# A change to a kernel

A Trainium2 kernel in Tile. Each change is traced through the code before it is run; then its result is given, and at the end why.

## The inputs

From the reference program:

~~~python
D_MODEL = 1024
BATCH = 1
SEQ = 256
DEPTH = 2
CHUNK = 64
MEM_LEN = 256
HEAD_GROUP = 64
A_WIDTH = 384
B_WIDTH = 320
C_WIDTH = 320
MIX_WIDTH = A_WIDTH + B_WIDTH + C_WIDTH
N_MIX_GROUPS = MIX_WIDTH // HEAD_GROUP
C_GROUPS = C_WIDTH // HEAD_GROUP
A_KERNEL = 31
B_KERNEL = 3
GMLP_BLOCK = 128
PROJ_WIDTH = 2 * A_WIDTH + 3 * B_WIDTH + 2 * C_WIDTH
X_HEADS = 4
X_HEAD_DIM = D_MODEL // X_HEADS
D_FF = 2816
N_EXPERTS = 8
TOP_K = 2
D_EXPERT = 3584
N_DENSE = (DEPTH + 1) // 2
N_MOE = DEPTH // 2
EPS = 1e-6
kernel_name = "hybrid_conv_gmlp_moe_encoder"
_drawn_inputs = setup_inputs
def setup_inputs(seed: int = 0) -> dict:
    key = jax.random.key(seed)
    ks = jax.random.split(key, 32)
    f32 = jnp.float32
    def nrm(k, shape, scale):
        return jax.random.normal(k, shape, f32) * scale
    def gain(k, shape):
        return 1.0 + 0.02 * jax.random.normal(k, shape, f32)
    return {
        "x": nrm(ks[0], (BATCH, SEQ, D_MODEL), 1.0),
        "mem": nrm(ks[1], (BATCH, MEM_LEN, D_MODEL), 1.0),
        "norm_mix_g": gain(ks[2], (DEPTH, D_MODEL)),
        "w_in": nrm(ks[3], (DEPTH, D_MODEL, PROJ_WIDTH), D_MODEL ** -0.5),
        "conv_a_w": nrm(ks[4], (DEPTH, A_KERNEL, A_WIDTH), A_KERNEL ** -0.5),
        "conv_a_b": nrm(ks[5], (DEPTH, A_WIDTH), 0.02),
        "ln_a_g": gain(ks[6], (DEPTH, A_WIDTH)),
        "ln_a_b": nrm(ks[7], (DEPTH, A_WIDTH), 0.02),
        "conv_b_w": nrm(ks[8], (DEPTH, B_KERNEL, B_WIDTH), B_KERNEL ** -0.5),
        "ln_c_g": gain(ks[9], (DEPTH, C_WIDTH)),
        "ln_c_b": nrm(ks[10], (DEPTH, C_WIDTH), 0.02),
        "gmlp_ws": nrm(ks[11], (DEPTH, C_GROUPS, GMLP_BLOCK, GMLP_BLOCK), GMLP_BLOCK ** -0.5),
        "gmlp_b": 1.0 + nrm(ks[12], (DEPTH, C_GROUPS, GMLP_BLOCK), 0.1),
        "mix_out_g": gain(ks[13], (DEPTH, MIX_WIDTH)),
        "w_mix_out": nrm(ks[14], (DEPTH, MIX_WIDTH, D_MODEL), MIX_WIDTH ** -0.5),
        "norm_x_g": gain(ks[15], (DEPTH, D_MODEL)),
        "norm_mem_g": gain(ks[16], (DEPTH, D_MODEL)),
        "w_xq": nrm(ks[17], (DEPTH, D_MODEL, D_MODEL), D_MODEL ** -0.5),
        "w_xkv": nrm(ks[18], (DEPTH, D_MODEL, 2 * D_MODEL), D_MODEL ** -0.5),
        "w_xo": nrm(ks[19], (DEPTH, D_MODEL, D_MODEL), D_MODEL ** -0.5),
        "norm_ffn_g": gain(ks[20], (DEPTH, D_MODEL)),
        "ffn_w_gate": nrm(ks[21], (N_DENSE, D_MODEL, D_FF), D_MODEL ** -0.5),
        "ffn_w_up": nrm(ks[22], (N_DENSE, D_MODEL, D_FF), D_MODEL ** -0.5),
        "ffn_w_down": nrm(ks[23], (N_DENSE, D_FF, D_MODEL), D_FF ** -0.5),
        "moe_router": nrm(ks[24], (N_MOE, D_MODEL, N_EXPERTS), D_MODEL ** -0.5),
        "moe_w_gate": nrm(ks[25], (N_MOE, N_EXPERTS, D_MODEL, D_EXPERT), D_MODEL ** -0.5),
        "moe_w_up": nrm(ks[26], (N_MOE, N_EXPERTS, D_MODEL, D_EXPERT), D_MODEL ** -0.5),
        "moe_w_down": nrm(ks[27], (N_MOE, N_EXPERTS, D_EXPERT, D_MODEL), D_EXPERT ** -0.5),
        "norm_final_g": gain(ks[28], (D_MODEL,)),
    }
def setup_inputs(seed=0):
    import zlib
    import numpy as np
    out = dict(_drawn_inputs(seed))
    spreads = {}
    factors = {'ln_c_g': 3.771,
     'ln_c_b': 3.247,
     'norm_x_g': 8.0,
     'norm_mem_g': 3.846,
     'norm_final_g': 7.483,
     'norm_ffn_g': 3.169}
    for name, (base, spread) in spreads.items():
        noise = np.random.default_rng([zlib.crc32(name.encode()), seed]).standard_normal(out[name].shape)
        drawn = base * np.exp(spread * noise) if base else spread * noise
        out[name] = __import__('jax').numpy.asarray(drawn.astype(out[name].dtype))
    for name, factor in factors.items():
        out[name] = (out[name] * factor).astype(out[name].dtype)
    return out
~~~

## The kernel

This version passes the check below. Parts that the changes do not touch are left out, as marked.

~~~python
import contextlib
import numpy as np
import concourse.bass as bass
from concourse import mybir
F32 = mybir.dt.float32
F32R = mybir.dt.float32r
BF16 = mybir.dt.bfloat16
I32 = mybir.dt.int32
AF = mybir.ActivationFunctionType
OP = mybir.AluOpType
AX = mybir.AxisListType
SP_ = mybir.EngineType.SP
P = 128
D = 1024
S = 256
NT = S // P
KC = D // P
AW, BW, CW = 384, 320, 320
AK, BK = 31, 3
HEADS = 4
FF = 2816
NE = 8
FE = 3584
EPS = 1e-6
RSQRT_SEED = 1597463007.0
C_MIX, C_X, C_MEM, C_FFN, C_OUT = 0, 8, 16, 24, 32
C_AW, C_AB, C_BW, C_GB = 40, 133, 136, 145
NCC = 150
KORD = [6, 7, 4, 5, 3, 0, 1, 2]
ORDER = ["L 13 s b k a 4 k 5 k m 8 g 11 r k k 41 k 68 k 30 x t k 183 v1000 v8 33",
         "7 b s a k k k 4 m g 23 k k r k 42 k 86 v 31 t 14 v4 66"]
TAPS = [(3, 4, 1), (3, 4, 2)]
SCALE_A = [1, 1]
ATTEND = ["q0 q1 S0 q2 S1 T0 q3 O0 T1 S2 S3 O1.T2.T3.O2.O3.",
          "q0 q1 S0 q2 T0 S1 q3 T1 O0 S2 S3 O1..T2 T3.O2 O3.."]
# ... lines 36 to 45 stand in the diff
NJ = FE // 512
SMALL_BUFS = 24
def trunk(tc, x, xt_in, mem, mt_in, wa, wb, wc, wl0, wk1, wl1, wff, wmoe, cc, tk, moec, ident_d, gfin, out):
    nc = tc.nc
    PE, ACT, DVE, POOL = nc.tensor, nc.scalar, nc.vector, nc.gpsimd
    with contextlib.ExitStack() as c:
        c.enter_context(tc.manual_schedule())
# ... lines 53 to 59 stand in the diff
        def nm(s):
            n_[0] += 1
            return f"{s}{n_[0]}"
        def R(shape, dt=F32, s="r"):
            return rp.tile(shape, dt, name=nm(s), tag="r")
        def M(shape, dt=F32, s="m"):
            return mp.tile(shape, dt, name=nm(s), tag="m")
        def T(shape, dt=F32):
            return sp.tile(shape, dt, name=nm("t"), tag="t")
        def mm(s="mm"):
            return pp.tile([P, 512], F32, name=nm(s), tag="mm")
        h = [cp.tile([P, D], F32, name=f"h{t}") for t in range(NT)]
        ident = cp.tile([P, P], F32, name="ident")
        cct = cp.tile([P, 2 * NCC], F32, name="cct")
        warm = sp.tile([P, 1], F32, name="warm", tag="t")
        nc.gpsimd.memset(warm, 0.0)
        def table(f):
            ACT.activation(warm, warm, f)
        table(AF.Sigmoid)
        xraw = R([P, KC, S], s="xr")
        def load_first():
            nc.sync.dma_start(out=cct, in_=cc)
            for k0, k1 in ((0, 2), (2, 4), (4, 8)):
                nc.sync.dma_start(out=xraw[:, k0:k1], in_=xt_in[:, k0:k1])
        def load_rest():
            nc.sync.dma_start(out=h[0], in_=x[0:P, :])
            nc.sync.dma_start(out=h[1], in_=x[P:S, :])
            nc.sync.dma_start(out=ident, in_=ident_d)
        def col(l, i, n=1):
            return cct[:, l * NCC + i:l * NCC + i + n]
        bg = []
        def pop(n):
            while n and bg:
                q = bg.pop(0)
                q.pop(0)()
                if q:
                    bg.append(q)
                n -= 1
        class Stream:
            def __init__(self, srcs, ahead):
                self.src = srcs
                self.parts = [(i, j, w, f) for i, (_, w, full) in enumerate(srcs) for j, f in enumerate(full)]
                self.ahead = ahead
                self.raw, self.split, self.nd, self.ns, self.i = {}, {}, 0, 0, 0
                self.tiles = {}
                self.wide = False
            def dma(self, upto, then=None):
                while self.nd < min(upto, len(self.src)):
                    a, w, full = self.src[self.nd]
                    n = len(full)
                    r = R([P, n * w], s="w")
                    if callable(a):
                        a = a()
                    if self.nd:
                        nc.sync.dma_start(out=r, in_=a)
                    else:
                        for j in range(n):
                            nc.sync.dma_start(out=r[:, j * w:(j + 1) * w], in_=a[:, j * w:(j + 1) * w])
                            if then and j == 0:
                                then()
                    self.raw[self.nd] = r
                    self.nd += 1
            def do_split(self):
                c, j, w, full = self.parts[self.ns]
                self.dma(c + 1)
                if full:
                    self.split[self.ns] = self.raw[c][:, j * w:(j + 1) * w]
                    self.ns += 1
                    self.dma(c + self.ahead)
# ... lines 129 to 136 stand in the diff
                r = self.raw[c][:, ws]
                ACT.activation(hi[:, ws], r, AF.Copy)
                DVE.tensor_tensor(lo[:, ws], r, hi[:, ws].bitcast(F32), op=OP.subtract)
                for i in range(j, j + m):
                    ws = slice(i * w, (i + 1) * w)
                    self.split[self.ns] = hi[:, ws], lo[:, ws]
                    self.ns += 1
                self.dma(c + self.ahead)
# ... lines 145 to 152 stand in the diff
            def many(self, n):
                return [self.get(held=j) for j in range(n)]
        def mm3(ps, ah, al, bh, bl, start, stop):
            PE.matmul(ps, ah, bh, start=start, stop=False)
            PE.matmul(ps, ah, bl, start=False, stop=False)
            PE.matmul(ps, al, bh, start=False, stop=stop)
        def tok(t):
            return slice(t * P, (t + 1) * P)
        def rsqrt(v, n):
            y, vh = T([P, n]), T([P, n])
            DVE.tensor_scalar(y.bitcast(I32), v.bitcast(I32), -0.5, RSQRT_SEED, op0=OP.mult, op1=OP.add)
            DVE.tensor_scalar(vh, v, -0.5, None, op0=OP.mult)
            a = T([P, n])
            for _ in range(3):
                pop(1)
                if n <= 2:
                    for j in range(n):
                        yj = y[:, j:j + 1]
                        DVE.scalar_tensor_tensor(a[:, j:j + 1], yj, yj, vh[:, j:j + 1], op0=OP.mult, op1=OP.mult)
                else:
                    DVE.tensor_tensor(a, y, y, op=OP.mult)
                    DVE.tensor_tensor(a, a, vh, op=OP.mult)
                pop(1)
                DVE.scalar_tensor_tensor(y, a, 1.5, y, op0=OP.add, op1=OP.mult)
            return y
        class Rms:
            def __init__(self, src):
                self.src = src
                self.nt = len(src)
                self.ss = T([P, self.nt, 2])
            def sq(self, t, n):
                src = self.src[t][:, n * 512:(n + 1) * 512]
                ACT.activation(M([P, 512], BF16, s="jk"), src, AF.Square, accum_out=self.ss[:, t, n:n + 1])
            def r(self):
                v = T([P, self.nt])
                DVE.tensor_tensor(v, self.ss[:, :, 0], self.ss[:, :, 1], op=OP.add)
                DVE.tensor_scalar(v, v, 1.0 / D, EPS, op0=OP.mult, op1=OP.add)
                return rsqrt(v, self.nt)
            def all(self):
                for t in range(self.nt):
                    for n in range(2):
                        self.sq(t, n)
                return self.r()
        def evict_hl(hi, lo, ps):
            ACT.activation(hi, ps, AF.Copy)
            DVE.tensor_tensor(lo, ps, hi.bitcast(F32), op=OP.subtract)
        def evict_bank(items):
            for hi, lo, ps, g in items:
                ACT.activation(hi, ps, AF.Copy, scale=g)
            for hi, lo, ps, g in items:
                DVE.scalar_tensor_tensor(lo, ps, g, hi.bitcast(F32), op0=OP.mult, op1=OP.subtract)
        class XT:
            def __init__(self, s="xt"):
                self.t = [R([P, 2, 4, S], F32R, s=s) for _ in range(2)]
            def hi(self, k, sl=slice(None)):
                return self.t[k // 4][:, 0, k % 4, sl]
            def lo(self, k, sl=slice(None)):
                return self.t[k // 4][:, 1, k % 4, sl]
        def transpose_in(xt, xs, l, gcol, ks):
            for k0 in range(0, len(ks), 2):
                kk = ks[k0:k0 + 2]
                ps = mm().rearrange("p (k s) -> p k s", k=2)
                for j, k in enumerate(kk):
                    for t in range(NT):
                        PE.transpose(ps[:, j, tok(t)], xs[:, t, k * P:(k + 1) * P], ident)
                evict_bank([(xt.hi(k), xt.lo(k), ps[:, j, :], col(l, gcol + k)) for j, k in enumerate(kk)])
        class Norm:
            def __init__(self, l, gcol, split=True, more=()):
                self.l, self.g, self.split = l, gcol, split
                self.xt = XT() if split else None
                self.xf = None if split else R([P, KC, S], s="xf")
                self.rms = Rms(h + list(more))
            def T(self, t, k0s=(0, 4)):
                for k0 in k0s:
# ... lines 227 to 231 left out
                    if self.split:
                        evict_bank([(self.xt.hi(k, tok(t)), self.xt.lo(k, tok(t)), p_, g) for k, p_, g in src])
# ... lines 234 to 244 left out
            def load(self, raw, k0, k1):
                ks = range(k0, k1)
                gs = [col(self.l, self.g + k) for k in ks]
                for k, g in zip(ks, gs):
                    ACT.activation(self.xt.hi(k), raw[:, k, :], AF.Copy, scale=g)
                for k, g in zip(ks, gs):
                    DVE.scalar_tensor_tensor(self.xt.lo(k), raw[:, k, :], g, self.xt.hi(k).bitcast(F32),
# ... lines 252 to 255 left out
        def proj_cm(st, xt, ps):
            wh, wl = st.get()
            for k in range(KC):
                w = slice(k * P, (k + 1) * P)
                mm3(ps, wh[:, w], wl[:, w], xt.hi(k), xt.lo(k), k == 0, k == KC - 1)
# ... lines 261 to 263 left out
        def out_parts(parts, ks, accs, src, first, last, nxt):
            for t in range(NT):
                for n in range(2):
                    w = slice(n * 512, (n + 1) * 512)
                    for i, k in enumerate(ks):
                        a, b = src(k, t)
                        mm3(accs[t][n], a, b, parts[i][0][:, w], parts[i][1][:, w],
                            first and i == 0, last and i == len(ks) - 1)
                    if last:
# ... lines 273 to 279 left out
        def project_out(st, order, src, nxt, hook):
            accs = banks()
            for i, k in enumerate(order[:-3]):
# ... lines 283 to 285 left out
            out_parts(st.many(3), order[-3:], accs, src, False, True, nxt)
        mct = cp.tile([P, 256], F32, name="mct")
        rb = mct[:, 0:S]
        class MemRms:
            def load(self):
                self.m = R([P, NT, D], s="mem")
# ... lines 292 to 294 left out
            def diag(self, r):
                m = M([P, 3, P], s="dg")
# ... lines 297 to 306 left out
        class KV:
# ... lines 308 to 314 left out
            def keep_load(self, c):
                self.raw = R([P, 2, 1024], s="w")
                nc.sync.dma_start(out=self.raw, in_=wl1[c].rearrange("p (j w) -> p j w", j=2))
            def keep_split(self, c):
                hi, lo = R([P, 2, 1024], F32R, s="khi"), R([P, 2, 1024], F32R, s="klo")
                for j in range(2):
                    ACT.activation(hi[:, j], self.raw[:, j], AF.Copy)
                    DVE.tensor_tensor(lo[:, j], self.raw[:, j], hi[:, j].bitcast(F32), op=OP.subtract)
                    self.kept[2 + 2 * c + j] = hi[:, j], lo[:, j]
            def load(self):
                self.mt = R([P, KC, S], s="mt")
# ... lines 326 to 333 left out
            def k_block(self, st):
# ... lines 335 to 337 left out
                if i % 4 == 0:
                    self.k[hd // 2] = R([P, 2, 2, 2, S], F32R, s="k")
# ... lines 340 to 342 left out
                for k in range(KC):
                    ks = slice(k * P, (k + 1) * P)
                    if type(w) is tuple:
                        mm3(self.kps[:, d, :], w[0][:, ks], w[1][:, ks], self.ms.hi(k), self.ms.lo(k),
# ... lines 347 to 360 left out
            def v_head(self, st, mid=None):
                hd = self.nv
                self.nv += 1
                if hd % 2 == 0:
                    self.v[hd // 2] = R([P, 2, 2, NT, S], F32R, s="v")
                ps = mm().rearrange("p (t s) -> p t s", t=2)
                parts = st.many(2)
                for t in range(NT):
                    for k in range(KC):
                        p_ = parts[k // 4]
                        w = slice((k % 4) * S, (k % 4 + 1) * S)
                        if type(p_) is tuple:
                            mm3(ps[:, t, :], self.ms.hi(k, tok(t)), self.ms.lo(k, tok(t)),
# ... lines 374 to 376 left out
                    if t == 0 and mid:
                        mid()
# ... lines 379 to 384 left out
        def token_group(st, xt, nb, width, per, taps, hooks):
            ps = [[mm("z") for _ in range(nb)] for _ in range(NT)]
            for i in range(KC // per):
                wh, wl = st.get()
                pop(taps)
                for t in range(NT):
                    for b in range(nb):
                        for j in range(per):
                            k = i * per + j
                            w = slice((j * nb + b) * width, (j * nb + b + 1) * width)
                            mm3(ps[t][b][:, 0:width], xt.hi(k, tok(t)), xt.lo(k, tok(t)),
# ... lines 396 to 399 left out
        def mixer(l, st, kv, norm, start):
            xt = norm.xt
            tkt = R([P, 2048], s="tk")
# ... lines 403 to 409 left out
            at, bt = R([P, 2048], s="ca"), R([P, 2048], s="cb")
# ... lines 411 to 426 left out
            def a_block(i, hooks):
                z = token_group(st, xt, 1, 2 * P, 4, TAPS[l][0], hooks)
                g = M([P, NT, P], s="g")
                sg = M([P, NT, P], s="sg")
# ... lines 431 to 452 left out
            y = R([P, NT, D], s="y")
            pr = []
            for t in range(NT):
                cg, p_, b_ = M([P, BW], s="cg"), M([P, BW], s="pr"), y[:, t, AW:AW + BW]
# ... lines 457 to 469 left out
            for t in range(NT):
                v, u = M([P, CW], s="cv"), y[:, t, AW + BW:]
# ... lines 472 to 497 left out
            def group_rms(c0, n, on_act):
# ... lines 499 to 501 left out
                def squares(g0=0, g1=ng):
                    for t in range(NT):
                        q = M([P, (g1 - g0) * 64], s="sq")
                        sq.append(q)
                        if on_act:
                            for g in range(g0, g1):
                                w = slice((g - g0) * 64, (g - g0 + 1) * 64)
                                ACT.activation(q[:, w], y[:, t, c0 + g * 64:c0 + (g + 1) * 64], AF.Square,
                                               accum_out=ss[:, t * ng + g:t * ng + g + 1])
                        else:
                            ACT.activation(q, y[:, t, c0:c0 + n], AF.Square)
                def scale():
# ... lines 514 to 520 left out
                    for t in range(NT):
                        yv = y[:, t, c0:c0 + n].rearrange("p (g c) -> p g c", c=64)
# ... lines 523 to 536 left out
            def c_mix():
                for t in range(NT):
# ... lines 539 to 542 left out
                    m = M([P, CW], s="mx")
# ... lines 544 to 591 left out
            project_out(st, KORD, lambda k, t: (yt.hi(k, tok(t)), yt.lo(k, tok(t))), nxt, hook)
            return nxt
        def attention(l, st, kv, norm, nxt):
# ... lines 595 to 603 left out
            def qproj(hd):
# ... lines 605 to 607 left out
                q[hd] = [M([P, 2, S], F32R, s="q") for _ in range(2)]
                evict_hl(q[hd][0], q[hd][1], ps)
            def scores(hd):
# ... lines 611 to 616 left out
                e = M([P, NT, S], s="p")
# ... lines 618 to 638 left out
            def p_transpose(hd):
# ... lines 640 to 644 left out
                pt[hd] = [M([P, NT, S], F32R, s="pt") for _ in range(2)]
                evict_hl(pt[hd][0], pt[hd][1], ps)
            def values(hd):
# ... lines 648 to 653 left out
                if hd % 2 == 0:
                    o[hd // 2] = R([P, 2, 2, 2, S], F32R, s="o")
# ... lines 656 to 661 left out
            parts = ATTEND[l].split(".")
            def hook(i):
                for w in parts[i].split():
# ... lines 665 to 673 left out
        class Step:
            ahead = before = mid = nxt = half = done = None
        def up(st, s, accs, mid=None):
            np_ = s.w // 128
            per = 1024 // s.w
            def part(i, wh, wl, t):
                for j in range(per):
                    k = i * per + j
                    w = slice(j * s.w, (j + 1) * s.w)
                    a, b = s.x(k, t)
                    mm3(accs[t][:, 0:s.w], a, b, wh[:, w], wl[:, w], k == 0, k == KC - 1)
            if mid:
                parts = st.many(np_)
                for t in range(NT):
                    for i in range(np_):
                        part(i, *parts[i], t)
                        if t == 0 and i == np_ // 2 - 1:
                            mid()
            else:
                for i in range(np_):
                    w = st.get()
                    for t in range(NT):
                        part(i, *w, t)
        def act_T(s):
            s.ah, s.al = [], []
            both = R([P, NT, 2, 512], F32R, s="ah")
# ... lines 700 to 707 left out
        def down(st, s, hook=None):
            nf = s.w // P
            if s.first:
                s.box["acc"] = banks()
            accs = s.box["acc"]
            def src(f, t):
                fs = slice(f * P, (f + 1) * P)
                return s.ah[t][:, fs], s.al[t][:, fs]
            if s.nxt:
                out_parts(st.many(nf), list(range(nf)), accs, src, False, True, s.nxt)
                return
            for f in range(nf):
                wh, wl = st.get()
                for t in range(NT):
                    for n in range(2):
                        w = slice(n * 512, (n + 1) * 512)
                        mm3(accs[t][n], *src(f, t), wh[:, w], wl[:, w], s.first and f == 0, False)
                if f == nf // 2 - 1 and hook:
                    hook()
        def swiglu(st, steps):
            prev = None
            for s in steps:
# ... lines 730 to 732 left out
                up(st, s, g, s.mid)
                s.a = []
                for t in range(NT):
                    a = M([P, 512], s="a")
                    ACT.activation(a[:, 0:s.w], g[t][:, 0:s.w], AF.Silu, scale=s.r(t))
                    s.a.append(a)
                if prev:
                    act_T(prev)
                u = [mm() for _ in range(NT)]
                up(st, s, u)
# ... lines 743 to 745 left out
                if prev:
                    down(st, prev, None if s is not steps[-1] else lambda: act_T(s))
                prev = s
            down(st, prev)
        def dense_ffn(st, norm, nxt, before):
# ... lines 751 to 756 left out
            for i, (c0, w) in enumerate(SPL):
                s = Step()
                s.w, s.box = w, box
                s.x = lambda k, t: (norm.xt.hi(k, tok(t)), norm.xt.lo(k, tok(t)))
                s.r = lambda t: norm.r[:, t:t + 1]
                s.first, s.last = i == 0, i == len(SPL) - 1
                if i == 0:
                    s.mid = first_mid
                s.before = before.get(i)
                if s.last:
# ... lines 767 to 772 left out
        def load_moe():
            f = M([P, P], s="tri")
# ... lines 775 to 779 left out
        def route(norm):
# ... lines 781 to 797 left out
            a, b = M([P, NT, NE, NE], s="rk"), M([P, NT, NE, NE], s="rk")
# ... lines 799 to 828 left out
            def permute(dst, src):
                m = M([P, NT, no, no], s="pm")
# ... lines 831 to 834 left out
            def sort():
# ... lines 836 to 839 left out
                a, b = M([P, no, no], s="so"), M([P, no, no], s="so")
# ... lines 841 to 886 left out
        class Final:
            def load(self):
                self.x, self.g = R([P, NT, D], s="fin"), R([P, D], s="gf")
# ... lines 890 to 911 left out
                        DVE.scalar_tensor_tensor(x, h[t][:, w], r[:, t:t + 1], self.g[:, w], op0=OP.mult, op1=OP.mult)
                        nc.sync.dma_start(out=out[t * P:(t + 1) * P, w], in_=x)
        class Place:
            def __init__(self, run, i, small):
                self.run, self.i, self.small = run, i, small
                self.n = HALF if small else P
            def gather(self):
                i, n = self.i, self.n
                slot, r, src = self.run.slot, self.run.r, self.run.src
                def one_hot():
                    self.pg = M([P, NT, n], s="pg")
                    self.back_ = M([P, NT, P], s="pb")
                    for t in range(NT):
                        DVE.tensor_scalar(self.pg[:, t, :], iota[:, 0:n], slot[:, t, i:i + 1], r[:, t:t + 1],
                                          op0=OP.is_equal, op1=OP.mult)
                    for t in range(NT):
                        q = P // n
                        DVE.tensor_scalar(self.back_[:, t, :].rearrange("p (q n) -> p q n", q=q),
                                          iota[:, 0:n].unsqueeze(1).to_broadcast([P, q, n]),
                                          slot[:, t, i:i + 1], None, op0=OP.is_equal)
                    self.xg = R([P, KC, 2, n], F32R, s="xg")
                def block(k0):
                    m = 512 // n
                    ps = mm()
                    for j in range(m):
                        kk = slice((k0 + j) * P, (k0 + j + 1) * P)
                        for t in range(NT):
                            PE.matmul(ps[:, j * n:(j + 1) * n], src(t)[:, kk], self.pg[:, t, :],
                                      start=t == 0, stop=t == NT - 1)
                    evict_bank([(self.xg[:, k0 + j, 0], self.xg[:, k0 + j, 1], ps[:, j * n:(j + 1) * n],
                                 col(1, C_FFN + k0 + j)) for j in range(m)])
                def back():
                    ps = mm()
                    for t in range(NT):
                        PE.transpose(ps[:, tok(t)], self.back_[:, t, :], ident)
                    self.scat = M([P, S], F32R, s="sc")
                    ACT.activation(self.scat, ps[:, 0:S], AF.Copy)
                return [one_hot] + [lambda k=k: block(k) for k in range(0, KC, 512 // n)] + [back]
            def prepare(self):
                first, *rest = self.gather()
                first()
                later.extend(rest)
            def half(self, n, acc):
                if not n:
                    self.y = R([P, 2, D], F32R, s="y")
                w = slice(n * 512, (n + 1) * 512)
                evict_hl(self.y[:, 0, w], self.y[:, 1, w], acc)
            def part(self, t, n):
                ps = mm()
                w = slice(n * 512, (n + 1) * 512)
                sc = self.scat[:, tok(t)]
                PE.matmul(ps, sc, self.y[:, 0, w], start=True, stop=False)
                PE.matmul(ps, sc, self.y[:, 1, w], start=False, stop=True)
                DVE.scalar_tensor_tensor(h[t][:, w], ps, self.run.comb[:, t, self.i:self.i + 1], h[t][:, w],
                                         op0=OP.mult, op1=OP.add)
            def done(self):
                later.append(lambda: None)
                for n in range(2):
                    for t in range(NT):
                        later.append(lambda t=t, n=n: self.part(t, n))
        class Block:
            def __init__(self, st, place, j):
                self.st, self.place, self.first, self.last = st, place, j == 0, j == NJ - 1
                self.small = place.small
            def product(self, x, out, items, first, last):
                if self.small:
                    ops = [(x[:, f].rearrange("p i s -> p (i s)"), it[i]) for i in range(2) for f, *it in items]
                else:
# ... lines 980 to 987 stand in the diff
                                  for q in range(2)]
                    self.product(self.place.xg, out, items, c == 0, c == 1)
            def copy(self, ps):
                m = M([P, 512], s="gu")
                ACT.activation(m, ps, AF.Copy)
                return m
            def turn(self, m):
                n = self.place.n
                ps = mm()
                for f in range(4):
                    w = m[:, f * P:(f + 1) * P]
                    if self.small:
                        PE.matmul(ps[:, f * n:(f + 1) * n], w, twice, start=True, stop=True)
                    else:
                        PE.transpose(ps[:, f * n:(f + 1) * n], w, ident)
                return ps[:, 0:4 * n]
            def gate(self):
                g = mm()
                self.up(g)
                if self.small:
                    self.g = self.copy(g)
# ... lines 1009 to 1017 stand in the diff
                    DVE.tensor_tensor(self.a, u, self.a, op=OP.mult)
            def gated(self):
                if self.small:
                    ps = self.turn(self.g)
# ... lines 1022 to 1036 stand in the diff
            def down(self, hook=None, end=None):
                p = self.place
                if self.first:
                    p.acc = [mm("acc") for _ in range(2)]
                for c in range(2):
                    parts = self.st.many(2)
                    for n in range(2):
                        w = slice(n * 512, (n + 1) * 512)
                        items = [(2 * c + i, wh[:, w], wl[:, w]) for i, (wh, wl) in enumerate(parts)]
                        self.product(self.hl, p.acc[n], items, self.first and c == 0, self.last and c == 1)
                        if self.last and c == 1:
                            p.half(n, p.acc[n])
                    if c == 0 and hook:
                        hook()
                if self.last:
                    (end or p.done)()
        class Run:
            def __init__(self, slot, comb, r, saved):
                self.slot, self.comb, self.r, self.saved = slot, comb, r, saved
            def src(self, t):
                return self.saved[0][:, t, :] if self.saved else h[t]
            def save(self):
                self.saved.append(R([P, NT, D], s="hs"))
                for t in range(NT):
                    ACT.activation(self.saved[0][:, t, :], h[t], AF.Copy)
            def blocks(self, st, steps, before):
                fin = Final()
                prev = None
                todo = [Block(st, p, j) for p, j in steps]
                for i, b in enumerate(todo):
                    last = i == len(todo) - 1
                    if i in before:
                        before[i]()
                    if last:
                        fin.load()
                    b.gate()
                    pe_later()
# ... lines 1074 to 1084 stand in the diff
                    pe_later()
                table(AF.Sqrt)
                prev.down(end=lambda: fin.all(prev.place.part))
        def merged():
            large = [(p, j) for p in [0] + list(range(1 + SMALL, NE)) for j in range(NJ)]
            small = [(p, j) for p in range(1, 1 + SMALL) for j in range(NJ)]
            order = large[:LEAD]
            for i in range(max(len(large) - LEAD, len(small))):
                order += small[i:i + 1] + large[LEAD + i:LEAD + i + 1]
            return order
        def chunks(order, at):
            src = []
            for i, (p, j) in enumerate(order):
                src += [at(p, 6 * j + c) for c in range(4)]
                if i:
                    q, k = order[i - 1]
                    src += [at(q, 6 * k + c) for c in (4, 5)]
            q, k = order[-1]
            src += [at(q, 6 * k + c) for c in (4, 5)]
            return [(a, 1024, (False, False)) for a in src]
        where = {}
        def dynamic(p, i):
            if not p:
                return wmoe[0, i]
            def ap():
                if p not in where:
                    where[p] = nc.values_load(where["tile"][0:1, p:p + 1], engines=[SP_], min_val=1, max_val=NE - 1)
                return wmoe[bass.ds(where[p], 1), i].rearrange("o p w -> (o p) w")
            return ap
        def moe(st, routed, weights, sort, combine):
            slot, comb, slotp, combp, which, bases, nmax, r, saved = routed
            where["tile"] = which
            order = merged()
            run = Run(slotp, combp, r, saved)
            places = [Place(run, p, 1 <= p <= SMALL) for p in range(NE)]
            places[0].run = Run(slot, comb, r, saved)
            st.wide = True
            first = places[0].gather()
            later.append(first.pop())
            later.append(combine)
            for i, f in enumerate(first):
                f()
                if i == 0:
                    for _ in range(2):
# ... lines 1129 to 1135 stand in the diff
                before.setdefault(i, []).append(f)
            add(LEAD, run.save)
            for p in range(1, NE):
                add(max(1, at[p, 0] - 3), places[p].prepare)
            run.blocks(st, [(places[p], j) for p, j in order],
                       {i: lambda fs=fs: [f() for f in fs] for i, fs in before.items()})
        def moe_rest(routed):
            slot, comb, slotp, combp, which, bases, nmax, r, saved = routed
            here = T([P, NT, NE])
            DVE.tensor_tensor(here, slot, bases.unsqueeze(1).to_broadcast([P, NT, NE]), op=OP.subtract)
# ... lines 1146 to 1152 stand in the diff
            run.blocks(st, [(places[p], j) for p, j in order],
                       {NJ * p - 1: places[p].prepare for p in range(1, NE)})
        def seq(a, n, w, full=None):
            full = full or (False,) * (n * a.shape[0])
            return [(a[i], w, full[i * n:(i + 1) * n]) for i in range(a.shape[0])]
        def group(l):
            return seq(wa[l], 2, 1024) + seq(wb[l], 2, 3 * BW) + seq(wc[l], 2, 2 * CW)
        def rest(l, a):
            f = tuple(x == "1" for x in FULL[l])
            n = l * KEPT
            f = f[2 * (l + n):14] + (False,) * 8 + f[14:16] + (False,) * 16
            return seq(a[n:], 2, 1024, f)
        one = (FULL[1][0] == "1",), (FULL[1][1] == "1",)
        st = Stream(group(0) + rest(0, wl0) + seq(wff, 2, 1024) + seq(wk1[0:1], 1, 1024, one[0]) + group(1)
                    + seq(wk1[1:2], 1, 1024, one[1]) + rest(1, wl1) + chunks(merged(), dynamic), 3)
        st.dma(2, load_first)
        load_rest()
        st.dma(3)
        kv = KV(0)
        norm = Norm(0, C_MIX)
        def start0():
            st.do_split()
            norm.load(xraw, 0, 2)
            norm.load(xraw, 2, 4)
            norm.load(xraw, 4, 8)
            st.do_split()
            def stats():
                norm.r = norm.rms.all()
            return stats
        norm = mixer(0, st, kv, norm, start0)
        nxt = Norm(0, C_FFN)
        attention(0, st, kv, norm, nxt)
        st.ahead = 4
        kv1 = KV(1)
        norm, nxt = nxt, Norm(1, C_MIX)
        steps = {0: [kv1.load], 1: [kv1.prep], 2: [kv1.split_m]}
        for c in range(KEPT):
            steps.setdefault(c + 1, []).append(lambda c=c: kv1.keep_load(c))
            steps.setdefault(c + 2, []).insert(0, lambda c=c: kv1.keep_split(c))
        dense_ffn(st, norm, nxt, {i: lambda fs=fs: [f() for f in fs] for i, fs in steps.items()})
        st.ahead = 3
        load_moe()
        norm = nxt
        def start1():
            kv1.k_block(st)
            table(AF.Sigmoid)
            norm.T(1)
            norm.stats()
# ... lines 1201 to 1207 stand in the diff
        with tc.If(nv > P):
            moe_rest(routed)
def _halves(blocks):
    a = np.stack(blocks)
    n = a.shape[0]
    return np.ascontiguousarray(a.reshape(n // 2, 2, P, 1024).transpose(0, 2, 1, 3).reshape(n // 2, P, 2048))
def _cm(w, cols):
    return w[:, cols].reshape(KC, P, P).transpose(1, 0, 2).reshape(P, 1024)
def _groups(a):
    w = a["w_in"]
    ga = np.stack([_halves([
        np.concatenate([w[l][:, o + i * P:o + (i + 1) * P] for o in (0, AW)], 1)
        .reshape(2, 4, P, 2 * P)[g].transpose(1, 0, 2).reshape(P, 1024)
        for i in range(3) for g in range(2)]) for l in range(2)])
    out = [ga]
    for c0, n in ((2 * AW, 3 * BW), (2 * AW + 3 * BW, 2 * CW)):
        v = w[:, :, c0:c0 + n]
        out.append(np.ascontiguousarray(
            v.reshape(2, KC // 2, 2, P, n).transpose(0, 1, 3, 2, 4).reshape(2, KC // 2, P, 2 * n)))
    return out
def _dense(l, a):
    def r(o, n):
        return list(range(o, o + n))
    wkv = a["w_xkv"][l]
    kb = [_cm(wkv, r(i * P, P)) for i in range(KC)]
    vb = []
    for hd in range(HEADS):
        v = wkv[:, D + hd * 256:D + (hd + 1) * 256].reshape(2, 4, P, 256)
        vb += [v[i].transpose(1, 0, 2).reshape(P, 1024) for i in range(2)]
    wm = a["w_mix_out"][l]
    mo = [wm[k * P:(k + 1) * P] for k in KORD]
    q = [_cm(a["w_xq"][l], r(i * P, P)) for i in range(KC)]
    xo = [a["w_xo"][l][k * P:(k + 1) * P] for k in range(KC)]
    rest = vb[0:6] + mo + vb[6:8] + q + xo
    if l == 0:
        return _halves(kb + rest)
    return np.stack(kb[0:2]), _halves(kb[2:8] + rest)
def _ffn_blocks(wg, wu, wd, spl):
    def up(w, c0, n):
        per = 1024 // n
        b = w[:, c0:c0 + n].reshape(KC // per, per, P, n)
        return [b[i].transpose(1, 0, 2).reshape(P, 1024) for i in range(KC // per)]
    def dn(c0, n):
        return [wd[c0 + f * P:c0 + (f + 1) * P] for f in range(n // P)]
    return [(up(wg, c0, n), up(wu, c0, n), dn(c0, n)) for c0, n in spl]
def _pipeline(steps):
    blocks = []
    prev = None
    for g, u, d in steps:
        blocks += g + u
        if prev is not None:
            blocks += prev
        prev = d
    return blocks + prev
def _layout(a):
    a = {k: np.asarray(v) for k, v in a.items()}
    f = {}
    f["x"] = a["x"][0]
    f["mem"] = a["mem"][0]
    for n in ("x", "mem"):
        f[n + "_t"] = a[n][0].T.reshape(KC, P, S).transpose(1, 0, 2)
    f["wa"], f["wb"], f["wc"] = _groups(a)
    f["wl0"] = _dense(0, a)
    f["wk1"], f["wl1"] = _dense(1, a)
    f["wff"] = _halves(_pipeline(_ffn_blocks(a["ffn_w_gate"][0], a["ffn_w_up"][0], a["ffn_w_down"][0], SPL)))
    moe = []
    for e in range(NE):
        steps = _ffn_blocks(a["moe_w_gate"][0, e], a["moe_w_up"][0, e], a["moe_w_down"][0, e],
                            [(j * 512, 512) for j in range(NJ)])
        moe.append(_halves([b for s in steps for p in s for b in p]))
    f["wmoe"] = np.stack(moe)
# ... lines 1279 to 1307 left out
_INS = ["x", "x_t", "mem", "mem_t", "wa", "wb", "wc", "wl0", "wk1", "wl1", "wff", "wmoe", "cc", "tk", "moec", "ident", "gfin"]
# ... lines 1309 to 1327 left out
~~~

## The check

Each version is built for the chip and then run in the instruction-level simulator with its race detector on. The run must end, and the outputs must be finite and agree with the reference within bounds. A version can fail by a data race, a semaphore race, a deadlock, NaN or inf, wrong values, a read of memory that it has not written, or a refusal by the build. The simulator fills memory that was never written with NaN and refuses most reads of bytes that still belong to an earlier tile. Tile gives a tile its slot at its first write; tiles of one tag take their slots in the order in which the code first writes them, while other ready work may be reordered; a deadlock over slots is found when the kernel is built.

## Change 1, to the kernel above

~~~diff
--- before.py
+++ after.py
@@ -36,10 +36,11 @@
 FULL = ["1111111110001100", "0110001111101100"]
 SPL = [(j * 512, min(512, FF - j * 512)) for j in range((FF + 511) // 512)]
 KEPT = 2
-R_BUFS = 16
+R_BUFS = 22
 M_BUFS = 8
-SPLIT_BUFS = 3
-SPLIT_AHEAD = 3
+SPLIT_BUFS, SPLIT_AHEAD = 3, 3
+WIDE_BUFS, WIDE_AHEAD = 5, 8
+WIDE_LOAD = 7
 HALF = 64
 SMALL = 4
 LEAD = 3
@@ -53,7 +54,6 @@
         cp = c.enter_context(tc.tile_pool(name="cp", bufs=1))
         rp = c.enter_context(tc.tile_pool(name="rp", bufs=R_BUFS))
         mp = c.enter_context(tc.tile_pool(name="mp", bufs=M_BUFS))
-        hp = c.enter_context(tc.tile_pool(name="hp", bufs=SPLIT_BUFS))
         sp = c.enter_context(tc.tile_pool(name="sp", bufs=SMALL_BUFS))
         pp = c.enter_context(tc.tile_pool(name="pp", bufs=8, space=bass.MemoryType.PSUM))
         n_ = [0]
@@ -129,8 +129,8 @@
                     return
                 n = len(self.src[c][2])
                 if c not in self.tiles:
-                    self.tiles = {c: (hp.tile([P, n * w], F32R, name=nm("hi"), tag="hi"),
-                                      hp.tile([P, n * w], F32R, name=nm("lo"), tag="lo"))}
+                    self.tiles = {c: (R([P, n * w], F32R, s="hi"),
+                                      R([P, n * w], F32R, s="lo"))}
                 hi, lo = self.tiles[c]
                 m = n - j if self.wide else 1
                 ws = slice(j * w, (j + m) * w)
@@ -145,8 +145,8 @@
             def get(self, held=0):
                 i = self.i
                 c0 = self.parts[i - held][0]
-                while (self.ns < min(i + 1 + SPLIT_AHEAD, len(self.parts))
-                       and self.parts[self.ns][0] < c0 + SPLIT_BUFS):
+                ahead, bufs = (WIDE_AHEAD, WIDE_BUFS) if self.wide else (SPLIT_AHEAD, SPLIT_BUFS)
+                while self.ns < min(i + 1 + ahead, len(self.parts)) and self.parts[self.ns][0] < c0 + bufs:
                     self.do_split()
                 self.i += 1
                 return self.split.pop(i)
@@ -980,8 +980,10 @@
                     ops = [(x[:, f, i], w) for f, wh, wl in items for i, w in ((0, wh), (0, wl), (1, wh))]
                 for i, (a, w) in enumerate(ops):
                     PE.matmul(out, a, w, start=first and i == 0, stop=last and i == len(ops) - 1)
-            def up(self, out):
+            def up(self, out, mid=None):
                 for c in range(2):
+                    if c and mid:
+                        mid()
                     items = []
                     for i, (wh, wl) in enumerate(self.st.many(2)):
                         items += [(4 * c + 2 * i + q, wh[:, q * 512:(q + 1) * 512], wl[:, q * 512:(q + 1) * 512])
@@ -1009,9 +1011,9 @@
                 else:
                     self.a = M([P, 512], s="a")
                     ACT.activation(self.a, g, AF.Silu)
-            def value(self):
+            def value(self, mid=None):
                 u = mm()
-                self.up(u)
+                self.up(u, mid)
                 if self.small:
                     self.u = self.copy(u)
                 else:
@@ -1022,15 +1024,14 @@
                     self.a = M([P, 4 * HALF], s="a")
                     ACT.activation(self.a, ps, AF.Silu)
             def hidden(self):
+                if self.small:
+                    DVE.tensor_tensor(self.a, self.turn(self.u), self.a, op=OP.mult)
+                else:
+                    self.a = self.turn(self.a)
+            def parts(self):
                 n = self.place.n
-                if self.small:
-                    ps = self.turn(self.u)
-                    self.hl = M([P, 4, 2, n], F32R, s="hl")
-                    DVE.tensor_tensor(self.a, ps, self.a, op=OP.mult)
-                    v = self.a.rearrange("p (f s) -> p f s", f=4)
-                else:
-                    v = self.turn(self.a).rearrange("p (f s) -> p f s", f=4)
-                    self.hl = R([P, 4, 2, n], F32R, s="hl")
+                self.hl = (M if self.small else R)([P, 4, 2, n], F32R, s="hl")
+                v = self.a.rearrange("p (f s) -> p f s", f=4)
                 hi, lo = self.hl[:, :, 0], self.hl[:, :, 1]
                 ACT.activation(hi, v, AF.Copy)
                 DVE.tensor_tensor(lo, v, hi.bitcast(F32), op=OP.subtract)
@@ -1074,11 +1075,14 @@
                     if prev:
                         prev.hidden()
                     pe_later()
-                    b.value()
+                    b.value(prev and prev.parts)
                     pe_later()
                     b.gated()
+                    def hidden():
+                        b.hidden()
+                        b.parts()
                     if prev:
-                        prev.down(b.hidden if last else None)
+                        prev.down(hidden if last else None)
                     pe_later()
                     prev = b
                 while later:
@@ -1129,7 +1133,7 @@
                         st.do_split()
                     weights()
                     sort()
-            st.ahead = R_BUFS - 7
+            st.ahead = WIDE_LOAD
             before = {}
             at = {x: i for i, x in enumerate(order)}
             def add(i, f):
@@ -1146,7 +1150,7 @@
             run = Run(here, comb, r, saved)
             places = [Place(run, p, False) for p in range(NE)]
             order = [(p, j) for p in range(NE) for j in range(NJ)]
-            st = Stream(chunks(order, lambda p, i: wmoe[p, i]), R_BUFS - 7)
+            st = Stream(chunks(order, lambda p, i: wmoe[p, i]), WIDE_LOAD)
             st.wide = True
             for f in places[0].gather():
                 f()
@@ -1201,7 +1205,7 @@
         norm = mixer(1, st, kv1, norm, start1)
         nxt = Norm(1, C_FFN, split=False)
         attention(1, st, kv1, norm, nxt)
-        st.ahead = R_BUFS - 2
+        st.ahead = 6 * LEAD - 4
         routed, *pieces = route(nxt)
         moe(st, routed, *pieces)
         nv = nc.values_load(routed[6][0:1, 0:1], min_val=0, max_val=S)
~~~

### Trace

1. Hunks in order.
- Constants: `R_BUFS` 16→22, `WIDE_BUFS, WIDE_AHEAD = 5, 8`, `WIDE_LOAD = 7`.
- Pool `hp` (tags hi and lo) is removed.
- `do_split` takes hi and lo from `R`, tag "r".
- `get` chooses its limits by `self.wide`.
- `up` and `value` take `mid`, called between their two c trips.
- `hidden` is cut in two: `hidden` leaves `self.a`, and `parts` writes `hl`.
- `blocks` passes `prev.parts` as `mid`, and a local `hidden` as the hook of the last `down`.
- `st.ahead` becomes 7 in the MoE, in `moe_rest` too, and `6 * LEAD - 4` = 14 before routing.

2. Space. The largest printed "r" tile is 2048 fp32, 8 KiB. Before: 16·8 = 128 KiB, plus hp with 2 tags · 3 · 8 = 48 KiB, giving 176 KiB. After: 22·8 = 176 KiB. The sum is unchanged, and no other pool grows.

3. Names. Do `hp` or the changed constants leave a dangling use? The printed uses are all replaced. `R` and `M` are closures of `trunk`, so `(M if self.small else R)(...)` resolves. `b.value(prev and prev.parts)` gives None on trip 0, and `if c and mid` skips it. The method `parts` does not clash with the local `parts` in `down`.

4. Is `hl` written before `down` reads it? Trip 1: block 0's `hidden` runs, then block 1's `value` calls block 0's `parts` after its c=0 products, then `prev.down` reads `self.hl`. On the last trip (i=55), block 54 gets `parts` in the same way. Block 55 runs `gated`, then the hook runs `b.hidden(); b.parts()` at c=0 of block 54's `down`, before `prev = b`, so the closure's `b` is block 55. The final `prev.down` finds its `hl`.

5. Operands. For a large block `self.a = self.turn(self.a)` is a PSUM slice of 512 fp32. ACT reads it, and DVE `tensor_tensor(lo, v, hi)` has one PSUM input, which is legal. For a small block the product is written in place to an SBUF tile with `self.turn(self.u)` as its only PSUM input. `parts` then reads 256 columns as 4·64, which matches `[P, 4, 2, 64]`.

6. PSUM slots. The large turn result now stays live across `pe_later` and the first half of `value`. Accumulators: 2 for the large place and 2 for the small place in progress, 4. Add the turned bank, u, and one transient bank of a deferred item: 7 of 8. The turned bank's readers in `parts` need nothing from later code. It fits.

7. M slots. A small `hl` is allocated after `self.u` was read, and `self.a` lives until `parts`. Worst small-after-small moment in `gated`: b.g, b.u, b.a and prev.hl, as before; prev.a is already dead. Between `hidden` and `parts` only prev.a and b's g or a are held, beside the place tiles. No added peak appears.

8. Merged order for the slot count. `large[:3]` gives indices 0-2. Small i is at 3+2i, and large 3+i at 4+2i up to 52, with small ones at 53-55. First indices: p1 3, p5 12, p2 17, p6 26, p3 31, p7 40, p4 45. Prepared at 1, 9, 14, 23, 28, 37, 42. Last indices: p0 10, p1 15, p5 24, p2 29, p6 38, p3 43, p7 52, p4 55.

9. Steady "r" count. Splitting chunk c when raws reach c+5 holds 6 raws. Splits c0..c0+4 hold 10. Others at index 9: xg0, xg1, xg5, the saved h, and the large hl of block 8: 5. Index 11: xg1, xg5, saved, hl, y0: 5. Index 15: xg1, xg5, xg2, saved, hl: 5. Indices 29 and 43 repeat that. Total 21 of 22. At the tail `fin.load` adds two, but at most 8 chunks remain, so 5·2+4 = 14 while the fifth is being split, plus 4 others. `moe_rest` holds xg, the next xg, saved, y and hl at most: 21.

10. Start of the MoE, where ahead was 14. If attention ends in `st.many(3)` of `project_out`, the held limit `c0 + 3` leaves MoE chunk 0 split and chunks 1 and 2 loaded. The attention call itself is in left-out lines. In `moe`, the first `do_split` splits chunk 1 and loads to 14; the second splits chunk 2 and loads to 15. Raws 3..15 = 13, splits 0..2 = 6, total 19. The gather then writes xg0: 20.

11. Block 0's first `get`: i=0, ns=6, the limit is ns<9 and chunk<5. Chunk 3: 13 raws + 8 splits + xg = 22. Raw 3 is then dead: 21. Chunk 4: hi4 makes 22, lo4 wants a 23rd. In strict code order that exceeds the pool by one. Is it a cycle?

12. lo4 is a DVE write. Chunk 0's hi and lo die at the c=0 matmuls of block 0's gate. Those stand later in code but on PE. They read xg0, hi0 and lo0, all first written earlier, and write a bank whose predecessors are evicted by earlier ACT and DVE work. They need neither lo4 nor any later "r" tile. PE has its own instruction stream, so it proceeds, frees two slots, and lo4 goes on. The excess is a stall: `manual_schedule` holds each engine to its own written order, not all engines to one order.

13. Next trips: chunk 5 holds 11 raws + splits 1..5 (10) + xg0 = 22. Chunk 6: 10+10+1 = 21. Raws fall until chunk 9, where `dma(16)` is a no-op, and chunk 10 reaches 17. Block 1's xg1 comes when raws are at most 9: 9+10+2 = 21. No second excess.

14. Register order. Does the load run before `where["tile"]` is set? The first three trips of `chunks` take chunks 0..15: 4+6, and 6 from the third. `dma(16)` stops at 15, all with p=0. Later dynamic chunks follow `where["tile"] = which`. The value 14 also equals the old 16−2.

15. Earlier phases. Old limits were 16 plus 3 hi and 3 lo; the non-wide limit stays at 3 chunks, 6 tiles, so 22 covers the sum wherever code order kept within 16. What sharing adds is one first-write order between loads and splits. Several R allocations of mixer and KV are left out, so an old excess there cannot be ruled out by count.

16. Data order. hi/lo tiles reusing a raw slot make a DMA write follow matmul reads, or an ACT write follow a DMA. Tile derives these semaphores from tile releases. Per the Trainium skill's DMA page, only the full completion increment shows landed data, and the code hand-places no wait that could break this.

17. Weighing. No value changes: the same products are made, with the same splits and sums. The one serious concern is the lo4 slot at block 0. It is closed by `PE.matmul(out, a, w, ...)` on chunk 0, which depends on nothing behind lo4. A deadlock remains the main alternative, there or in a left-out earlier phase. The forecast is a pass.

Verdict before the run: it passes the check (chance of passing: 70 in 100).

### Result

The version passed the check.

## Why change 1 passed

A near version read memory that it had not written, or went out of bounds:

~~~text
RuntimeError: Attempt to read data for sbuf tensor which_5674 (id: 594) accessed memory that's uninitialized
~~~

From that version to this one:

~~~diff
--- before.py
+++ after.py
@@ -1206,5 +1206,5 @@
         nxt = Norm(1, C_FFN, split=False)
         attention(1, st, kv1, norm, nxt)
-        st.ahead = 6 * LEAD - 3
+        st.ahead = 6 * LEAD - 4
         routed, *pieces = route(nxt)
         moe(st, routed, *pieces)
~~~

The place nearest to breaking is the first weight chunk whose address depends on the routing. The order begins with three blocks of expert place 0. The first three trips of `chunks` take 4 + 6 + 6 = 16 chunks, 0 to 15, all of place 0, and for these `if not p: return wmoe[0, i]` needs no register. Chunk 16 belongs to place 1, so its address comes from `nc.values_load(where["tile"][0:1, p:p + 1], ...)`, which reads `which`.

In `moe`, two `st.do_split()` calls stand before `weights()` and `sort()`. With chunk 0 already split, they split chunks 1 and 2 and end with `self.dma(c + self.ahead)`. At `6 * LEAD - 4` = 14 the second reaches `dma(16)`, and `while self.nd < min(upto, len(self.src))` stops after chunk 15. Then `st.ahead = WIDE_LOAD` = 7 brings chunk 16 only at the split of chunk 10 (`dma(17)`), after `sort()`.

The near version had 15, so the second call was `dma(17)`: chunk 16 evaluated its address there, and the simulator reported `which_5674` uninitialized. The writer of `which` stands in left-out lines; it is likely inside `sort()`. The rule comes from the code and the message: a tile must be written before `values_load` reads it.

On a chip. No chip run of this version is shown, and a pass in the simulator leaves that open.

The trace in hindsight. The forecast was right. Step 14 decided it with "`dma(16)` stops at 15", and the recount 4 + 6 + 6 = 16 agrees. Its other support, that later chunks "follow `where["tile"] = which`", guards nothing: the near version's chunk 16 followed that assignment too, and what matters is the write of the tile's contents before `values_load`. Step 17 ranked only the `lo4` slot as serious. The recount of step 11 gives 12 raws, 8 splits, `xg0`, then `hi4` and `lo4`: 23 against 22. The build and the pass settle that this is no deadlock, and settle the slot doubt of step 15. Step 10 rested on left-out attention lines, and step 15 on left-out allocations.

To carry over. When a prefetch depth changes, compute the highest chunk each early `do_split` can load, and check that any chunk whose address comes from a register is loaded only after the tile behind that register has been written, not merely named.
